# A change to a kernel

A Trainium2 kernel in raw Bass. Each change is traced through the code before it is run; then its result is given, and at the end why.

## The inputs

From the reference program:

~~~python
D_MODEL = 1024
BATCH = 1
SEQ = 1024
DEPTH = 2
GRID_W = 64
CTX_LEN = 256
BRANCH = 256
MIX_WIDTH = 4 * BRANCH
CONV_K = 3
ATT_HEADS = 4
ATT_KV_HEADS = 2
HEAD_DIM = 64
ROPE_THETA = 10000.0
Q_BLOCK = 128
HG_HEADS = 4
HG_DK = BRANCH // HG_HEADS
HG_DV = BRANCH // HG_HEADS
HG_CHUNK = 64
FN_GROUPS = 4
FN_DIM = BRANCH // FN_GROUPS
EPS = 1e-6
IN_SPLITS = (256, 256, 256, 256,
             256, 128, 128, 256,
             256, 256, 256, 256, 256,
             256, 256)
IN_COLS = 3584
DEPTH_2 = 1
N_ATTN_HEADS = 16
QK_NOPE_DIM = 64
QK_ROPE_DIM = 32
V_HEAD_DIM = 64
Q_LORA_RANK = 384
KV_LORA_RANK = 256
ATTN_SCALE = (QK_NOPE_DIM + QK_ROPE_DIM) ** -0.5
N_SSD_HEADS = 16
SSD_HEAD_DIM = 64
SSD_GROUPS = 2
HEADS_PER_GROUP = N_SSD_HEADS // SSD_GROUPS
SSD_STATE = 128
SSD_CONV = 5
SSD_CHUNK = 128
D_INNER = N_SSD_HEADS * SSD_HEAD_DIM
GN = SSD_GROUPS * SSD_STATE
XBC_WIDTH = D_INNER + 2 * GN
ATTN_WIDTH = N_ATTN_HEADS * V_HEAD_DIM
D_FF = 2816
FFN_CONV = 3
def setup_inputs(seed=0):
    out = dict(first_inputs(seed))
    for name, value in second_inputs(seed + 1).items():
        if name != "x":
            out[name + "_2"] = value
    return out
def setup_inputs(seed=0):
    import zlib
    import numpy as np
    out = dict(_drawn_inputs(seed))
    spreads = {}
    factors = {'ctx': 8.0,
     'c_ctx': 6.066,
     'q_norm_g': 8.0,
     'k_norm_g': 8.0,
     'hgrn_lb': 5.538,
     'hgrn_norm_g': 3.657,
     'ctx_2': 3.024,
     'q_norm_2': 8.0,
     'ssd_conv_b_2': 5.704,
     'ssd_d_2': 7.409,
     'ffn_conv_b_2': 8.0}
    for name, (base, spread) in spreads.items():
        noise = np.random.default_rng([zlib.crc32(name.encode()), seed]).standard_normal(out[name].shape)
        drawn = base * np.exp(spread * noise) if base else spread * noise
        out[name] = __import__('jax').numpy.asarray(drawn.astype(out[name].dtype))
    for name, factor in factors.items():
        out[name] = (out[name] * factor).astype(out[name].dtype)
    return out
~~~

## The kernel

This version passes the check below. Parts that the changes do not touch are left out, as marked.

~~~python
import numpy as np
import concourse.bass as bass
import concourse.mybir as mybir
from contextlib import ExitStack
from concourse.alu_op_type import AluOpType as ALU
ACT = mybir.ActivationFunctionType
# ... lines 7 to 12 stand in the diff
CTX, LAT = 256, 1024
T = CTX + LAT
NT, CT_, = T // P, CTX // P
BR = 256
EPS = 1e-6
HD = 64
HALF = 512
ALL_BLOCKS = [(0, CTX), (CTX, HALF), (CTX + HALF, HALF)]
# ... lines 21 to 28 left out
KF = DFF // P
NMOD = 2 * 3 * D + 6 * D
M2 = 2 * 3 * D
A_W = 0
W_SLOTS, W_BYTES = 3, KD * HALF * 4
A_A = A_W + W_SLOTS * W_BYTES
A_B = A_A + NT * D * 4
A_R = A_B + NT * D * 4
A_C = A_R + 77 * 1024
class K:
    def __init__(self, nc, dram, out):
        self.nc, self.d, self.out = nc, dram, out
        self.base = None
        self.n = 0
# ... lines 43 to 45 left out
    def sems(self, *names):
        self.n += 1
        return [self.nc.alloc_semaphore(f"{n}_{self.n}") for n in names]
# ... lines 49 to 51 left out
class Layout:
    def __init__(self, k, offset, end):
        self.k, self.o, self.end = k, offset, end
    def __call__(self, name, shape, dt=F32):
        size = int(np.prod(shape[1:])) * 4
        size = (size + 31) // 32 * 32
        assert self.o + size <= self.end, (name, self.o + size - self.end)
        t = self.k.at(name, shape, self.o, dt)
        self.o += size
        return t
class WeightStream:
    def __init__(self, k, chunks):
        self.k, self.chunks = k, chunks
        self.ring = [k.at(f"w{i}", [P, KD, HALF], A_W + i * W_BYTES) for i in range(W_SLOTS)]
        self.landed = [k.nc.alloc_semaphore(f"weights_landed{i}") for i in range(W_SLOTS)]
        self.products = k.nc.alloc_semaphore("products")
        self.count = 0
# ... lines 69 to 74 stand in the diff
        assert self.taken <= len(self.chunks)
        return range(first, first + n)
    def tile(self, c):
# ... lines 78 to 84 stand in the diff
            if c >= W_SLOTS:
                sp.wait_ge(self.products, self.end[c - W_SLOTS])
            sp.dma_start(self.tile(c), self.chunks[c][0].rearrange("(k p) n -> p k n", p=P)).then_inc(
                self.landed[c % W_SLOTS], 16)
            self.loaded += 1
    def wait(self, pe, c):
        pe.wait_ge(self.landed[c % W_SLOTS], 16 * (c // W_SLOTS + 1))
def weight_plan(d):
    plan = []
    def cols(w, a, b, step=HALF):
        for c in range(a, b, step):
            n = min(step, b - c)
            rows = w.shape[0]
# ... lines 98 to 100 left out
    for layer in range(2):
        cols(d["w_mod"][layer], 0, 3 * D)
    cols(d["w_mod_2"][0], 0, 6 * D)
    for layer in range(2):
# ... lines 105 to 115 left out
        if layer == 0:
            cols(d["dft_ctx"], 0, CTX)
        cols(d["dft_lat"], 0, LAT)
        cols(d["w_out"][layer], 0, D)
    w = d["w_in_2"][0]
    cols(w, 0, 512)
    cols(w, 512, O2_Z)
    cols(w, O2_Z, O2_XBC)
    cols(w, O2_XBC, O2_DT)
    cols(w, O2_DT, O2_DT + 32)
    cols(d["w_out_2"][0], 0, D)
    for j in range(0, DFF, 256):
        cols(d["w_up_2"][0], j, j + 256)
        cols(d["w_up_2"][0], DFF + j, DFF + j + 256)
    cols(d["w_down_2"][0], 0, D)
    return plan
def project(k, jobs):
    nc, ws, ps = k.nc, k.ws, k.ps
    evac_act, evac_dve = sems = k.sems("evacuated_by_act", "evacuated_by_dve")
    done_of = {"act": evac_act, "dve": evac_dve}
    groups, plan = [], []
    load = {"act": 0, "dve": 0}
    count = {"act": 0, "dve": 0}
    for j in jobs:
        chunks = ws.take((j["kt"] + KD - 1) // KD)
        subs = range((j["cols"] + P - 1) // P) if j["mode"] == "fm" else [0]
        mine = []
        for s in subs:
            for n, (t0, tn) in enumerate(j["toks"]):
                m = min(P, j["cols"] - s * P) if j["mode"] == "fm" else tn
# ... lines 146 to 164 left out
    with nc.Block() as block:
        @block.sync
        def _(sp):
            ws.load_until(sp, ws.taken)
        @block.tensor
        def _(pe):
            for j, chunks, mine in plan:
                for ci, c in enumerate(chunks):
                    ws.wait(pe, c)
                    w, kt = ws.tile(c), ws.chunks[c][1]
                    for g in mine:
                        if ci == 0 and g["before"]:
                            pe.wait_ge(done_of[g["before"]["by"]], g["before"]["count"])
                        for kk in range(kt):
# ... lines 179 to 185 left out
                            mm = pe.matmul(g["out"], lhs, rhs, start=(kx == 0), stop=(kx == j["kt"] - 1))
                        mm.then_inc(ws.products, 1)
        @block.scalar
        def _(act):
            for g in groups:
                if g["by"] == "act":
                    dst = g["job"]["dst"](g["sub"], g["n"])
                    act.wait_ge(ws.products, g["ready"])
                    func = ACT.Silu if g["do"] == "silu" else ACT.Copy
                    act.activation(dst, g["out"], func).then_inc(evac_act, 1)
        @block.vector
        def _(dve):
            for g in groups:
                if g["by"] == "dve":
                    dst = g["job"]["dst"](g["sub"], g["n"])
                    dve.wait_ge(ws.products, g["ready"])
                    if g["do"] == "mul":
                        dve.tensor_tensor(dst, g["out"], dst, ALU.mult).then_inc(evac_dve, 1)
                    else:
                        dve.tensor_copy(dst, g["out"]).then_inc(evac_dve, 1)
    k.done(sems)
def modulation(k):
    nc, ws, ps, d = k.nc, k.ws, k.ps, k.d
    lay = Layout(k, A_A, A_R)
# ... lines 210 to 214 left out
    chunks = ws.take(n)
    base = ws.count
    for i, c in enumerate(chunks):
        ws.end[c] = base + i + 1
# ... lines 219 to 223 left out
    def bias_of(i):
        row = i * HALF
# ... lines 226 to 228 left out
    with nc.Block() as block:
        @block.sync
        def _(sp):
            for i, name in enumerate(("c", "c_ctx", "c_2", "c_ctx_2")):
                src = d[name] if len(d[name].shape) == 1 else d[name][0]
                sp.dma_start(cond[:, i, :], src.rearrange("(k p) -> p k", p=P)).then_inc(cond_in, 16)
            ws.load_until(sp, ws.taken)
        @block.gpsimd
        def _(pool):
            for i in range(n):
                if i >= 4:
                    pool.wait_ge(summed, i - 3)
                pool.dma_start(bias[i % 4][:, :], bias_of(i)).then_inc(bias_in[i % 4], 16)
        @block.scalar
        def _(act):
            act.wait_ge(cond_in, 64)
            act.activation(act_c[:, :, :], cond[:, :, :], ACT.Silu).then_inc(silu_done, 1)
            for i in range(n):
                act.wait_ge(summed, i + 1)
                act.dma_start(d["mod"][:, i * HALF:(i + 1) * HALF], res[i % 4][:, :]).then_inc(stored[i % 4], 16)
            for i in range(4):
                act.wait_ge(stored[i], 16 * ((n - i + 3) // 4))
        @block.tensor
        def _(pe):
            pe.wait_ge(silu_done, 1)
            for i, c in enumerate(chunks):
# ... lines 255 to 258 left out
                for kk in range(KD):
                    mm = pe.matmul(ps[0:2, i % 8, :], act_c[:, s:s + 2, kk], ws.tile(c)[:, kk, :],
                                   start=(kk == 0), stop=(kk == KD - 1))
                mm.then_inc(ws.products, 1)
        @block.vector
        def _(dve):
            for i in range(n):
                dve.wait_ge(ws.products, base + i + 1)
                dve.wait_ge(bias_in[i % 4], 16 * (i // 4 + 1))
                if i >= 4:
                    dve.wait_ge(stored[i % 4], 16 * (i // 4))
                dve.tensor_tensor(res[i % 4][:, :], ps[0:2, i % 8, :], bias[i % 4][:, :],
                                  ALU.add).then_inc(summed, 1)
    k.done(sems + bias_in + stored)
def normalize(k, tiles, xt, mod_cols, gain, lay, y=None, gates=None, post=None, pre=None,
              stored=None):
    nc, ps, d = k.nc, k.ps, k.d
# ... lines 276 to 288 left out
    sems = k.sems("rows_in", "cols_in", "squared", "rooted", "dve_chain", "scaled",
                  "transposed", "evac_act", "evac_dve", "gate_ready")
    (rows_in, cols_in, squared, rooted, chain, scaled, transposed, evac_act, evac_dve, gate_ready) = sems
    x_in = k.sems(*[f"x_in{i}" for i in range(NX)])
    sems = sems + x_in
    if stored is None:
        stored = k.sems(*[f"sum_stored{i}" for i in range(NX)])
        sems = sems + stored
# ... lines 297 to 311 left out
    with nc.Block() as block:
        @block.gpsimd
        def _(pool):
            if xt is not None:
                for s in streams if mod_cols else ():
                    for j in range(2):
                        o = mod_cols[j]
                        pool.dma_start(cols[:, s, j, :], d["mod"][s, o:o + D].rearrange("(k p) -> p k", p=P)
                                       ).then_inc(cols_in, 16)
                pool.dma_start(gcol[:, :], gain.rearrange("(k p) -> p k", p=P)).then_inc(cols_in, 16)
# ... lines 322 to 395 left out
        def _(act):
# ... lines 397 to 412 left out
            for n, w in enumerate(tiles):
# ... lines 414 to 420 left out
                if xt is not None:
                    if w["res"]:
                        act.wait_ge(chain, step_ready[n, "sum2" if pre is not None else "sum"])
# ... lines 424 to 431 left out
        def _(pe):
            if xt is not None:
                for n, w in enumerate(tiles):
                    pe.wait_ge(scaled, n + 1)
                    for half in range(2):
                        if n >= 2:
                            pe.wait_ge((evac_act, evac_dve)[half], n - 1)
                        for q in range(4):
                            kk = 4 * half + q
                            mm = pe.transpose(ps[:, 4 + 2 * (n % 2) + half, q * P:(q + 1) * P],
                                              xn[n % 2][:, kk * P:(kk + 1) * P], k.ident[:, :])
                        mm.then_inc(transposed, 1)
# ... lines 444 to 475 left out
def conv_branch(k, layer, parts, yt):
    nc, d = k.nc, k.d
    cb, cc, cv, cz = parts
    lay = Layout(k, A_C - 1024, A_C)
    taps = lay("taps", [P, 2, 3])
    taps_in, chain = sems = k.sems("taps_in", "dve_chain")
    with nc.Block() as block:
        @block.sync
        def _(sp):
            for j in range(3):
                sp.dma_start(taps[:, :, j], d["conv_w"][layer, j].rearrange("(c p) -> p c", p=P)).then_inc(taps_in, 16)
            k.ws.load_until(sp, k.ws.taken)
# ... lines 488 to 508 left out
def heads_prepare(k, layer, qkv, qt, kt, v, lay):
    nc, d, ps = k.nc, k.d, k.ps
# ... lines 511 to 518 left out
    (tables_in, chain, mean_done, rooted, turned, transposed, q_out, k_out, ones_done) = sems = k.sems(
        "tables_in", "dve_chain", "mean_done", "rooted", "turned", "transposed", "q_out", "k_out", "ones_done")
    with nc.Block() as block:
        @block.sync
        def _(sp):
            for h in range(NH):
                g = d["q_norm_g"] if h < NQ else d["k_norm_g"]
                sp.dma_start(gains[:, h, :], g[layer:layer + 1, :].to_broadcast([P, HD])).then_inc(tables_in, 16)
            sp.dma_start(cos[:, :, :], d["rope1"][0].rearrange("(t p) f -> p t f", p=P)).then_inc(tables_in, 16)
            sp.dma_start(sin[:, :, :], d["rope1"][1].rearrange("(t p) f -> p t f", p=P)).then_inc(tables_in, 16)
            k.ws.load_until(sp, k.ws.taken)
        @block.gpsimd
        def _(pool):
            for g in range(2):
                src = qkv[:, :, NH * HD + g * HD:NH * HD + (g + 1) * HD]
                pool.memset(v[:, :, g, HD:2 * HD], 1.0)
                pool.tensor_copy(v[:, :, g, 0:HD], src)
                pool.tensor_copy(v[:, :, g, 2 * HD:3 * HD], src)
        @block.vector
        def _(dve):
# ... lines 539 to 556 left out
            for t in range(NT):
                x = qkv[:, t, 0:NH * HD].rearrange("p (h e) -> p h e", h=NH)
                link(dve.tensor_tensor(x, x, stat[:, t, :].unsqueeze(2).to_broadcast([P, NH, HD]), ALU.mult))
                last = dve.tensor_tensor(x, x, gains[:, :, :], ALU.mult)
                if t >= CT_:
# ... lines 562 to 571 left out
                    last = dve.tensor_tensor(x2, o2, t2[:, :, :], ALU.add)
                last.then_inc(turned, 1)
# ... lines 574 to 577 left out
        def _(act):
            act.wait_ge(mean_done, 1)
            act.activation(stat[:, :, :], stat[:, :, :], ACT.Sqrt).then_inc(rooted, 1)
            for t in range(NT):
                act.wait_ge(transposed, t + 1)
                act.copy(qt[0:HD, :, t * P:(t + 1) * P],
                         ps[0:HD, t % 2, :].rearrange("p (h c) -> p h c", h=NQ)).then_inc(q_out, 1)
        @block.tensor
        def _(pe):
            for t in range(NT):
                pe.wait_ge(turned, t + 1)
                if t >= 2:
                    pe.wait_ge(q_out, t - 1)
                    pe.wait_ge(k_out, t - 1)
                for h in range(NH):
                    o = ps[0:HD, t % 2, h * P:(h + 1) * P] if h < NQ else ps[0:HD, 4 + t % 2, (h - NQ) * P:(h - NQ + 1) * P]
# ... lines 594 to 628 stand in the diff
                r = w["row"]
                pe.wait_ge(maxed, q0[u + 1])
                if u >= 1:
                    pe.wait_ge(row_set, u)
                for i in range(w["nq"] // P):
                    mm = pe.matmul(ps[r:r + 1, 3, i * P:(i + 1) * P], mx[u % 2][:, i:i + 1], k.ident[:, :],
                                   start=True, stop=True)
                mm.then_inc(turned, 1)
# ... lines 637 to 649 stand in the diff
                if i == 0 and u >= 2:
                    pe.wait_ge(normed, u - 1)
                pe.wait_ge(exped, g + 1)
                pe.matmul(ps[:, 6 + u % 2, 0:w["nq"]], w["v"](i), pt[g % NPT][:, 0:w["nq"]],
                          start=(i == 0), stop=(i == n - 1)).then_inc(pv_done, 1)
            for i in range(units[0]["nq"] // P):
                row_scores(0, i)
            turn(0)
# ... lines 658 to 682 stand in the diff
                    act.wait_ge(st_ready, g + 1)
                    if g >= NPT:
# ... lines 685 to 692 stand in the diff
            def link(ins):
                ins.then_inc(chain, 1)
                n[0] += 1
                dve.wait_ge(chain, n[0])
            def maxima(u, i):
                w = units[u]
                dve.wait_ge(s_ready, q0[u] + i + 1)
                if i == 0 and u >= 2:
                    dve.wait_ge(turned, u - 1)
# ... lines 702 to 707 stand in the diff
                nq, bank = w["nq"], 6 + u % 2
                dve.wait_ge(pv_done, k0[u + 1])
                link(dve.reciprocal(rec[a:a + 64, 0:nq], ps[b:b + 64, bank, 0:nq]))
                if gated:
                    link(dve.tensor_tensor(rec[a:a + 64, 0:nq], rec[a:a + 64, 0:nq], w["out"], ALU.mult))
                dve.tensor_tensor(w["out"], ps[a:a + 64, bank, 0:nq], rec[a:a + 64, 0:nq],
                                  ALU.mult).then_inc(normed, 1)
                dve.wait_ge(normed, u + 1)
# ... lines 716 to 721 stand in the diff
    k.done(sems)
LEVELS = [64, 32, 16, 8, 4, 2, 1]
NL = len(LEVELS)
def recurrence_gates(k, layer, direction, fx, key, lay):
    nc, d = k.nc, k.d
    e = [lay(f"e{i}", [P, T]) for i in range(2)]
    m = [lay(f"m{i}", [P, T]) for i in range(2)]
# ... lines 729 to 731 left out
    lb_in, chain, done = sems = k.sems("lb_in", "dve_chain", "act_done")
# ... lines 733 to 736 left out
        def _(sp):
            if LB:
                for j in range(2):
                    sp.dma_start(lbp[:, j, :], d["hgrn_lb"][direction, j].rearrange("(c p) -> p c", p=P)
                                 ).then_inc(lb_in, 16)
            k.ws.load_until(sp, k.ws.taken)
# ... lines 743 to 807 left out
def recurrence(k, direction, q, key, a, v, o, outputs, lay):
    nc, ps, d = k.nc, k.ps, k.d
# ... lines 810 to 816 left out
    S = [lay(f"s{i}", [P, 2, HD]) for i in range(2)]
# ... lines 818 to 831 left out
    with nc.Block() as block:
        @block.sync
        def _(sp):
            sp.dma_start(masks[:, :, :], d["level_masks"][direction]).then_inc(masks_in, 16)
            k.ws.load_until(sp, k.ws.taken)
# ... lines 837 to 854 left out
        def _(act):
            for u, t in enumerate(order):
# ... lines 857 to 864 left out
                ins.then_inc(exped, 1)
# ... lines 866 to 871 left out
                if u >= 1:
                    act.wait_ge(s_ready, u)
                act.copy(ket[:, :], ps[:, 4, 0:BR]).then_inc(ket_out, 1)
        @block.vector
        def _(dve):
# ... lines 877 to 884 left out
            def scale(u, t):
                qs, ks = q[:, :, t * P:(t + 1) * P], key[:, :, t * P:(t + 1) * P]
                dve.wait_ge(exped, u + 1)
# ... lines 888 to 900 left out
            def finish(u, t):
# ... lines 902 to 916 left out
                dve.wait_ge(s_ready, u + 1)
# ... lines 918 to 938 left out
        def _(pe):
            scales = 0
            for u, t in enumerate(order):
# ... lines 942 to 946 left out
                for c in range(2):
                    mm = pe.transpose(ps[:, 4, c * P:(c + 1) * P], ke[:, c, :], k.ident[:, :])
                mm.then_inc(ke_t, 1)
                if want[u]:
                    scales += 2
                    pe.wait_ge(scaled, scales)
                    for l in range(NL + 1):
# ... lines 954 to 956 left out
                        for h in range(4):
# ... lines 958 to 966 left out
                            mm = pe.matmul(ps[:, 2 * (g % 2) + par, o0:o0 + P], x, y, start=True, stop=True)
                        if half:
                            mm.then_inc(products, 1)
# ... lines 970 to 972 left out
                for h in range(4):
                    c, p0 = h // 2, (h % 2) * HD
                    mm = pe.matmul(ps[p0:p0 + HD, 5, c * HD:(c + 1) * HD], ket[:, h * HD:(h + 1) * HD],
                                   v[:, t, h * HD:(h + 1) * HD], start=True, stop=True)
                mm.then_inc(s_ready, 1)
                if want[u]:
# ... lines 979 to 981 left out
                    for h in range(4):
# ... lines 983 to 985 left out
                        mm = pe.matmul(out, qe[j % 2][p0:p0 + HD, c, :], S[u % 2][p0:p0 + HD, c, :], start=False, stop=True)
                    mm.then_inc(o_ready, 1)
    k.done(sems)
def recurrence_norm(k, layer, o, yt, t_from, lay):
    nc, ps, d = k.nc, k.ps, k.d
# ... lines 991 to 993 left out
    gain_in, chain, mean_done, rooted, transposed, evacuated = sems = k.sems(
        "gain_in", "dve_chain", "mean_done", "rooted", "transposed", "evacuated")
    k_scaled = [0]
    groups = [(0, 2), (2, 4), (6, 4)] if t_from == 0 else [(2, 4), (6, 4)]
    with nc.Block() as block:
        @block.sync
        def _(sp):
            sp.dma_start(gain[:, :], d["hgrn_norm_g"][layer].rearrange("(c p) -> p c", p=P)).then_inc(gain_in, 16)
            k.ws.load_until(sp, k.ws.taken)
# ... lines 1003 to 1029 left out
        def _(act):
            st = stat[:, t_from:NT, :]
            act.wait_ge(mean_done, 1)
            act.activation(st, st, ACT.Sqrt).then_inc(rooted, 1)
        @block.tensor
        def _(pe):
            pe.wait_ge(chain, k_scaled[0])
            for g, (t0, tn) in enumerate(groups):
                for c in range(2):
                    for i in range(tn):
                        mm = pe.transpose(ps[:, 2 * g + c, i * P:(i + 1) * P], o[:, t0 + i, c * P:(c + 1) * P],
                                          k.ident[:, :])
                    mm.then_inc(transposed, 1)
    k.done(sems)
def fourier_channels(k, fu, z, lay):
    nc, ps, d = k.nc, k.ps, k.d
# ... lines 1046 to 1049 left out
        def _(sp):
            sp.dma_start(tab[:, :, :], d["dft_channels"]).then_inc(tab_in, 16)
            k.ws.load_until(sp, k.ws.taken)
        @block.tensor
        def _(pe):
            pe.wait_ge(tab_in, 16)
            for t in range(NT):
                if t >= 4:
                    pe.wait_ge(out_act, t - 3)
                    pe.wait_ge(out_dve, t - 3)
                for c in range(2):
                    pe.matmul(ps[:, 2 * (t % 4) + c, 0:2 * P], fu[:, c, t * P:(t + 1) * P], tab[:, :, :],
                              start=True, stop=True).then_inc(ready, 1)
        @block.scalar
        def _(act):
            for t in range(NT):
                act.wait_ge(ready, 2 * t + 1)
                act.copy(z[:, t, :, 0:P], ps[:, 2 * (t % 4), 0:2 * P].rearrange("p (a b) -> p a b", a=2)
                         ).then_inc(out_act, 1)
        @block.vector
        def _(dve):
            for t in range(NT):
                dve.wait_ge(ready, 2 * t + 2)
                dve.tensor_copy(z[:, t, :, P:2 * P], ps[:, 2 * (t % 4) + 1, 0:2 * P].rearrange("p (a b) -> p a b", a=2)
                                ).then_inc(out_dve, 1)
    k.done(sems)
def mixer_layer(k, layer, XT, YT):
# ... lines 1077 to 1083 left out
    def fm(cols, dst, do, toks, ct0=0):
        return dict(mode="fm", x=x, kt=KD, cols=cols, toks=toks, do=do,
                    dst=lambda s, n: dst(s + ct0)[:, toks[n][0]:toks[n][0] + toks[n][1]])
    def tm(cols, dst, do, toks):
        return dict(mode="tm", x=x, kt=KD, cols=cols, toks=toks, do=do, dst=dst)
    lay = Layout(k, A_R, A_C - 1024)
    parts = [lay(n, [P, 2, T]) for n in ("cb", "cc", "cv", "cz")]
    def conv_dst(i):
        return lambda s: parts[i + s // 2][:, s % 2, :]
    project(k, [fm(HALF, conv_dst(0), "copy", ALL_BLOCKS),
# ... lines 1094 to 1117 stand in the diff
    project(k, [fm(BR, lambda c: q[:, c, :], "silu", ALL_BLOCKS),
                tm(BR, lambda s, n: v[:, n, :], "copy", all_tiles),
                fm(BR, lambda c: YT[:, 4 + c, :], "silu", ALL_BLOCKS)])
    for direction in range(2):
        project(k, [fm(BR, lambda c: a[:, c, :], "copy", ALL_BLOCKS)])
        recurrence_gates(k, layer, direction, a, key, Layout(k, lay.o, A_C))
        recurrence(k, direction, q, key, a, v, o, range(nt0, NT), Layout(k, lay.o, A_C))
    recurrence_norm(k, layer, o, YT, nt0, Layout(k, lay.o, A_C))
    lay = Layout(k, A_R, A_C)
    fu, z = lay("fu", [P, 2, T]), lay("z", [P, NT, 2, BR])
# ... lines 1128 to 1146 left out
    nc, ps, d = k.nc, k.ps, k.d
# ... lines 1148 to 1153 left out
    (in_, squared, mean_done, rooted, chain, scaled, transposed, out_act, out_dve) = sems = k.sems(
        "tables_in", "squared", "mean_done", "rooted", "dve_chain", "scaled", "transposed", "out_act", "out_dve")
    with nc.Block() as block:
        @block.sync
        def _(sp):
            sp.dma_start(cs[:, 0, :, :], d["rope2_tm"][0].rearrange("(t p) f -> p t f", p=P)).then_inc(in_, 16)
            sp.dma_start(cs[:, 1, :, :], d["rope2_tm"][1].rearrange("(t p) f -> p t f", p=P)).then_inc(in_, 16)
            sp.dma_start(gq[:, :], d["q_norm_2"][0].rearrange("(c p) -> p c", p=P)).then_inc(in_, 16)
            sp.dma_start(gkv[:, :], d["kv_norm_2"][0].rearrange("(c p) -> p c", p=P)).then_inc(in_, 16)
            k.ws.load_until(sp, k.ws.taken)
# ... lines 1164 to 1233 left out
def query_rope(k, cqT, qr, lay, lay2):
    nc, ps, d = k.nc, k.ps, k.d
# ... lines 1236 to 1239 left out
    tab_in, w_in0, w_in1, ready, used, done, chain = sems = k.sems(
        "tables_in", "w_plain_in", "w_swapped_in", "ready", "w_used", "turned", "dve_chain")
    with nc.Block() as block:
# ... lines 1243 to 1254 left out
        def _(pe):
            for g in range(4):
                pe.wait_ge(w_in0, 16 * (g + 1))
                pe.wait_ge(w_in1, 16 * (g + 1))
                for b in range(2):
# ... lines 1260 to 1262 left out
                    for i in range(2):
                        for c in range(3):
                            mm = pe.matmul(ps[:, 2 * (j % 2) + i, :], w[i][:, c, :], cqT[:, c, b * HALF:(b + 1) * HALF],
                                           start=(c == 0), stop=(c == 2))
                        mm.then_inc(ready, 1)
# ... lines 1268 to 1281 left out
def pair_projections(k, p, cqT, ckvT, krT, qr, Q, Kt, V, wts):
    nc, ps, d = k.nc, k.ps, k.d
# ... lines 1284 to 1286 left out
    with nc.Block() as block:
        @block.sync
        def _(sp):
            for dst, src in ((wq, "wq_nope"), (wk, "wk_nope"), (wv, "wv")):
                sp.dma_start(dst[:, :, :], d[src][:, p * P:(p + 1) * P].rearrange("(c p) n -> p c n", p=P)
                             ).then_inc(w_in, 16)
            k.ws.load_until(sp, k.ws.taken)
        @block.tensor
        def _(pe):
            pe.wait_ge(w_in, 48)
            for b in range(2):
# ... lines 1298 to 1300 left out
                mm.then_inc(q_ready, 1)
            for b, (t0, tn) in enumerate(ALL_BLOCKS):
# ... lines 1303 to 1305 left out
                mm.then_inc(k_ready, 1)
            for t in range(NT):
# ... lines 1308 to 1310 left out
                if t % 4 == 3 or t == NT - 1:
                    mm.then_inc(v_ready, 1)
        @block.scalar
        def _(act):
            for b in range(2):
                act.wait_ge(q_ready, b + 1)
                act.copy(Q[0][0:64, b * HALF:(b + 1) * HALF], ps[0:64, b, :])
                act.copy(Q[1][64:128, b * HALF:(b + 1) * HALF], ps[64:128, b, :])
            for b, (t0, tn) in enumerate(ALL_BLOCKS[:2]):
                act.wait_ge(k_ready, b + 1)
                act.copy(Kt[0][0:64, t0:t0 + tn], ps[0:64, 2 + b, 0:tn])
                act.copy(Kt[1][64:128, t0:t0 + tn], ps[64:128, 2 + b, 0:tn])
        @block.vector
        def _(dve):
# ... lines 1325 to 1328 left out
            if p == 0:
# ... lines 1330 to 1333 left out
                dve.memset(Kt[1][32:64, :], 0.0).then_inc(out_dve, 1)
# ... lines 1335 to 1351 left out
        def _(sp):
            for dst, src in moves:
                sp.dma_start(dst, src).then_inc(moved, 16)
            sp.wait_ge(moved, 16 * len(moves))
            k.ws.load_until(sp, k.ws.taken)
def ssd_conv(k, j0, raw, conv, xs, bt, ct, btm, lay):
    nc, ps, d = k.nc, k.ps, k.d
    taps = lay("taps", [P, 6, 4])
    taps_in, chain, convolved, activated, transposed, out_act, out_dve = sems = k.sems(
        "taps_in", "dve_chain", "convolved", "activated", "transposed", "out_act", "out_dve")
    groups = [(0, 4), (4, 4), (8, 2)]
    turned = [j for j in range(4) if j0 + j < 10]
# ... lines 1364 to 1373 left out
        def _(sp):
            for i in range(5):
                sp.dma_start(taps[:, i, :], d["ssd_conv_w_2"][0, i, j0 * P:(j0 + 4) * P].rearrange("(c p) -> p c", p=P)
                             ).then_inc(taps_in, 16)
            sp.dma_start(taps[:, 5, :], d["ssd_conv_b_2"][0, j0 * P:(j0 + 4) * P].rearrange("(c p) -> p c", p=P)
                         ).then_inc(taps_in, 16)
            k.ws.load_until(sp, k.ws.taken)
# ... lines 1381 to 1434 left out
ND = 32
def ssd_decays(k, dt, w_end, tot, eac, ac, dta, tri, skip, lay):
    nc, ps, d = k.nc, k.ps, k.d
# ... lines 1438 to 1441 left out
    in_, chain, acts, sums = sems = k.sems("rows_in", "dve_chain", "act_done", "sums")
    mark = {}
    with nc.Block() as block:
# ... lines 1445 to 1465 left out
            mark["end"] = link(dve.tensor_tensor(t2[:, :, :], ps[:, 1, 0:N].rearrange("p (t c) -> p t c", t=NT),
                                                 ac[:, :, :], ALU.subtract))
# ... lines 1468 to 1470 left out
        def _(sp):
            sp.dma_start(bias[:, :], d["ssd_dt_bias_2"].rearrange("a b c -> a (b c)").to_broadcast([P, ND])).then_inc(in_, 16)
            sp.dma_start(alog[:, :], d["ssd_a_log_2"].rearrange("a b c -> a (b c)").to_broadcast([P, ND])).then_inc(in_, 16)
            sp.dma_start(tri[:, :, :], d["tri"]).then_inc(in_, 16)
            sp.dma_start(skip[:, :], d["ssd_d_2"][0:1, :].to_broadcast([P, NH2])).then_inc(in_, 16)
            k.ws.load_until(sp, k.ws.taken)
# ... lines 1477 to 1489 left out
        def _(pe):
# ... lines 1491 to 1495 left out
            mm.then_inc(sums, 1)
# ... lines 1497 to 1499 left out
def ssd_scan(k, direction, xs, bt, ct, btm, dt, dta, tri, w_end, tot, eac, ac, y, skip, lay):
    nc, ps, d = k.nc, k.ps, k.d
    order = [0, 1] + list(range(CT_, NT)) if direction == 0 else [1, 0] + list(range(NT - 1, CT_ - 1, -1))
    xw = [lay(f"xw{i}", [P, D]) for i in range(2)]
    S = [lay(f"s{i}", [P, D]) for i in range(2)]
    tmp = lay("tmp", [P, HALF])
    if direction == 0:
        xd = [lay(f"xd{i}", [P, D]) for i in range(2)]
        cb = lay("cb", [P, 2, P])
        E = [lay(f"e{i}", [P, 4, P]) for i in range(2)]
# ... lines 1510 to 1522 left out
    with nc.Block() as block:
        @block.sync
        def _(sp):
            k.ws.load_until(sp, k.ws.taken)
# ... lines 1527 to 1546 left out
        def _(pe):
            for u, t in enumerate(order):
# ... lines 1549 to 1561 left out
                if dr == 0 and t >= CT_:
                    for g in range(2):
# ... lines 1564 to 1567 left out
                        def sums(m):
# ... lines 1569 to 1577 left out
                            mm.then_inc(a_ready, 1)
                        def diag(m):
# ... lines 1580 to 1589 left out
                            mm.then_inc(diag_done, 1)
# ... lines 1591 to 1597 left out
        def _(dve):
# ... lines 1599 to 1606 left out
            for u, t in enumerate(order):
# ... lines 1608 to 1624 left out
                for g in range(2):
                    sl = slice(g * HALF, (g + 1) * HALF)
                    s0, s1 = S[u % 2][:, sl], S[(u + 1) % 2][:, sl]
# ... lines 1628 to 1630 left out
                if dr == 0 and t >= CT_:
                    for g in range(2):
# ... lines 1633 to 1639 left out
                        def cap(m):
                            w, q = divmod(m, 2)
                            nq = quad(i, g, w, q)
                            dve.wait_ge(a_ready, nq + 1)
                            if nq >= 2:
                                dve.wait_ge(diag_done, nq - 1)
# ... lines 1646 to 1650 left out
                        def mask(m):
                            w, q = divmod(m, 2)
                            nq = quad(i, g, w, q)
                            dve.wait_ge(exped, nq + 1)
# ... lines 1655 to 1671 left out
        def _(act):
            if dr == 0:
                for m in range(len(lat_units) * 8):
                    act.wait_ge(capped, m + 1)
                    act.activation(E[m % 2][:, :, :], E[m % 2][:, :, :], ACT.Exp).then_inc(exped, 1)
    k.done(sems)
def ffn_up(k, XT, G, lay):
    nc, ws, ps, d = k.nc, k.ws, k.ps, k.d
# ... lines 1680 to 1682 left out
    chunks = ws.take(KF)
# ... lines 1684 to 1690 left out
    (taps_in, padded, gate_out, chain, convolved, activated, done) = sems = k.sems(
        "taps_in", "padded", "gate_out", "dve_chain", "convolved", "activated", "done")
# ... lines 1693 to 1695 left out
    with nc.Block() as block:
        @block.sync
        def _(sp):
            for i in range(3):
                sp.dma_start(taps[:, i, :], d["ffn_conv_w_2"][0, i].rearrange("(c p) -> p c", p=P)).then_inc(taps_in, 16)
            sp.dma_start(taps[:, 3, :], d["ffn_conv_b_2"][0].rearrange("(c p) -> p c", p=P)).then_inc(taps_in, 16)
            ws.load_until(sp, ws.taken)
        @block.tensor
        def _(pe):
            for jj in range(KF // 2):
                for which in range(2):
                    c = chunks[2 * jj + which]
                    ws.wait(pe, c)
                    for i in range(2):
# ... lines 1710 to 1712 left out
                        for b in range(2):
                            for kk in range(KD):
                                mm = pe.matmul(ps[:, 4 * (j % 2) + 2 * which + b, :], ws.tile(c)[:, kk, i * P:(i + 1) * P],
                                               XT[:, kk, CTX + b * HALF:CTX + (b + 1) * HALF],
                                               start=(kk == 0), stop=(kk == KD - 1))
                        mm.then_inc(ws.products, 1)
        @block.gpsimd
        def _(pool):
            for i in range(2):
                pool.memset(g_raw[i][:, 0:1], 0.0)
                pool.memset(g_raw[i][:, LAT + 1:LAT + 2], 0.0).then_inc(padded, 1)
# ... lines 1724 to 1767 left out
        def _(sp):
            sp.dma_start(k.ident[:, :], k.d["ident"]).then_inc(in_, 16)
            sp.wait_ge(in_, 16)
    k.done(sems)
def checkpoint(k, n):
    pass
def build_program(nc, d, out):
    k = K(nc, d, out)
    k.base = (nc.sbuf_base + 31) // 32 * 32
    with ExitStack() as ctx:
        k.ps = ctx.enter_context(nc.psum_tensor("ps", [P, 8, HALF], F32))
        k.ident = k.at("ident", [P, P], A_C)
        k.ws = WeightStream(k, weight_plan(d))
        k.out_stored = k.sems("out_stored0", "out_stored1", "out_stored2")
        k.buf = [k.at("buf_a", [P, KD, T], A_A), k.at("buf_b", [P, KD, T], A_B)]
        scratch = lambda: Layout(k, A_R, A_C)
        ctx.enter_context(nc.allow_non_contiguous_dma(reason="vectors of 1024 laid out over the partitions"))
        first(k)
        modulation(k)
        def rows(name, t):
            a = d[name]
            a = a[0] if len(a.shape) == 3 else a
            t0 = t if name.startswith("ctx") else t - CT_
            return a[t0 * P:(t0 + 1) * P, :]
        def tile(t, src, res=False, store=None, yt=None):
            return dict(t=t, stream=int(t < CT_), src=rows(src, t), res=res, yt=t if yt is None else yt,
# ... lines 1794 to 1804 left out
def second_block(k, XA, rows, tile):
# ... lines 1806 to 1808 left out
    def x(kx, t0, tn):
        return XA[:, kx, t0:t0 + tn]
    lay = Layout(k, A_R, A_C)
    tail = lambda: Layout(k, A_B + 32 * 1024, A_R)
    attnT = k.at("attn_t", [P, KD, LAT], A_B)
    qr = lay("qr", [P, 4, LAT])
# ... lines 1815 to 1820 stand in the diff
    query_rope(k, cqT, qr, Layout(k, after, A_C), tail())
    lay = Layout(k, after, A_C)
    Kt = [lay(f"kt{i}", [P, T]) for i in range(2)]
    Q = [lay(f"q{i}", [P, LAT]) for i in range(2)]
    V = lay("v", [P, NT, 3 * HD])
    end = lay.o
    lw = tail()
    wts = [lw("wq", [P, 3, P]), lw("wk", [P, 2, P]), lw("wv", [P, 2, P])]
# ... lines 1829 to 1842 stand in the diff
    spill(k, [(d["attn"].rearrange("(c p) t -> p c t", p=P), attnT[:, :, :]),
              (d["z"].rearrange("(t p) n -> p t n", p=P), z[:, :, :])])
    lay = Layout(k, A_R, A_C)
    xs = lay("xs", [P, NT, D])
    bt, ct, btm = lay("bt", [P, 2, T]), lay("ct", [P, 2, T]), lay("btm", [P, NT, 2 * P])
    taps_lay = lay.o
    raw, conv = k.at("xbc_raw", [P, 4, T], A_B), k.at("xbc_conv", [P, 4, T], A_B + 4 * T * 4)
    for j0 in range(0, 12, 4):
        project(k, [dict(mode="fm", x=x, kt=KD, cols=HALF, toks=ALL_BLOCKS, do="copy",
# ... lines 1852 to 1863 left out
    lay = Layout(k, A_R + KD * T * 4, A_C)
# ... lines 1865 to 1878 left out
    lay = Layout(k, A_R, A_C)
# ... lines 1880 to 1891 left out
    normalize(k, final, None, None, None, Layout(k, A_R, A_C), y=down, gates=M2 + 5 * D,
              post=d["ffn_post_norm_2"][0], stored=k.out_stored)
def constants():
# ... lines 1895 to 1914 left out
    row, col = np.arange(LAT) // 64, np.arange(LAT) % 64
    f1 = (np.float32(10000.0) ** (-np.arange(16, dtype=np.float32) / np.float32(16))).astype(np.float32)
    row, col = row.astype(np.float32), col.astype(np.float32)
# ... lines 1918 to 1953 left out
~~~

## The check

Each version is built for the chip and then run in the instruction-level simulator with its race detector on. The run must end, and the outputs must be finite and agree with the reference within bounds. A version can fail by a data race, a semaphore race, a deadlock, NaN or inf, wrong values, a read of memory that it has not written, or a refusal by the build. The simulator fills memory that was never written with NaN and refuses most reads of bytes that still belong to an earlier tile.

## Change 1, to the kernel above

~~~diff
--- before.py
+++ after.py
@@ -7,6 +7,7 @@
 AX = mybir.AxisListType
 F32 = mybir.dt.float32
 U32 = mybir.dt.uint32
+F32R = mybir.dt.float32r
 P = 128
 D = 1024
 KD = D // P
@@ -69,6 +70,7 @@
         self.end = {}
         self.loaded = 0
         self.taken = 0
+        self.held = False
     def take(self, n):
         first = self.taken
         self.taken += n
@@ -78,7 +80,7 @@
         _, kt, cols = self.chunks[c]
         return self.ring[c % W_SLOTS][:, 0:kt, 0:cols]
     def load_until(self, sp, last):
-        while self.loaded < min(last + W_SLOTS, len(self.chunks)):
+        while self.loaded < min(last + (0 if self.held else W_SLOTS), len(self.chunks)):
             c = self.loaded
             if c >= W_SLOTS and c - W_SLOTS not in self.end:
                 break
@@ -594,35 +596,66 @@
                     mm = pe.transpose(o, qkv[:, t, h * HD:(h + 1) * HD], k.ident[:, :])
                 mm.then_inc(transposed, 1)
     k.done(sems)
-def attention(k, units, lay, scale, gated):
+def attention(k, units, lay, lay2, scale, gated):
     nc, ps = k.nc, k.ps
     NPT = 3
-    pt = [lay(f"pt{i}", [P, HALF]) for i in range(NPT)]
-    mx = [lay(f"mx{i}", [P, 4]) for i in range(2)]
-    rec = lay("rec", [P, HALF])
-    (s_ready, maxed, turned, row_set, st_ready, exped, pv_done, chain, normed) = sems = k.sems(
-        "row_scores", "row_maxed", "max_turned", "max_row_set", "scores", "probs", "pv", "dve_chain", "normed")
+    kh = [lay(f"k_high{i}", [P, T], F32R) for i in range(2)]
+    kl = [lay(f"k_low{i}", [P, T], F32R) for i in range(2)]
+    qh = [lay(f"q_high{i}", [P, HALF], F32R) for i in range(2)]
+    ql = [lay(f"q_low{i}", [P, HALF], F32R) for i in range(2)]
+    pt = [lay2(f"pt{i}", [P, HALF]) for i in range(NPT)]
+    mx = [lay2(f"mx{i}", [P, 4]) for i in range(2)]
+    rec = lay2("rec", [P, HALF])
+    (k_high, k_low, q_high, q_low, s_ready, maxed, turned, row_high, row_set, st_ready, exped, pv_done, chain,
+     normed) = sems = k.sems("k_high", "k_low", "q_high", "q_low", "row_scores", "row_maxed", "max_turned",
+                             "max_row_high", "max_row_set", "scores", "probs", "pv", "dve_chain", "normed")
     U = len(units)
     q0, k0 = [0], [0]
     for u in units:
         q0.append(q0[-1] + u["nq"] // P)
         k0.append(k0[-1] + u["nk"] // P)
+    last_of = {w["kid"]: u for u, w in enumerate(units)}
     with nc.Block() as block:
         @block.sync
         def _(sp):
             k.ws.load_until(sp, k.ws.taken)
+        @block.gpsimd
+        def _(pool):
+            seen = -1
+            for u, w in enumerate(units):
+                kid = w["kid"]
+                if kid != seen:
+                    seen = kid
+                    a, b = w["rows_max"]
+                    if kid >= 2:
+                        pool.wait_ge(st_ready, k0[last_of[kid - 2] + 1])
+                    pool.tensor_copy(kh[kid % 2][a:b, :], w["k"][a:b, :]).then_inc(k_high, 1)
+                    pool.wait_ge(k_high, kid + 1)
+                    pool.tensor_tensor(kl[kid % 2][a:b, :], w["k"][a:b, :], kh[kid % 2][a:b, :].bitcast(F32),
+                                       ALU.subtract).then_inc(k_low, 1)
+                a, b = w["rows"]
+                nq = w["nq"]
+                if u >= 2:
+                    pool.wait_ge(st_ready, k0[u - 1])
+                pool.tensor_copy(qh[u % 2][a:b, 0:nq], w["q"][a:b, :]).then_inc(q_high, 1)
+                pool.wait_ge(q_high, u + 1)
+                pool.tensor_tensor(ql[u % 2][a:b, 0:nq], w["q"][a:b, :], qh[u % 2][a:b, 0:nq].bitcast(F32),
+                                   ALU.subtract).then_inc(q_low, 1)
         @block.tensor
         def _(pe):
             def row_scores(u, i):
                 w = units[u]
                 r0, r1 = w["rows"]
                 g = q0[u] + i
+                if i == 0:
+                    pe.wait_ge(k_high, w["kid"] + 1)
+                    pe.wait_ge(q_high, u + 1)
                 if g >= 1:
                     pe.wait_ge(maxed, g)
                 for b in range(0, w["nk"], HALF):
                     n = min(HALF, w["nk"] - b)
-                    mm = pe.matmul(ps[:, b // HALF, 0:n], w["q"][r0:r1, i * P:(i + 1) * P],
-                                   w["k"][r0:r1, b:b + n], start=True, stop=True)
+                    mm = pe.matmul(ps[:, b // HALF, 0:n], qh[u % 2][r0:r1, i * P:(i + 1) * P],
+                                   kh[w["kid"] % 2][r0:r1, b:b + n], start=True, stop=True)
                 mm.then_inc(s_ready, 1)
             def turn(u):
                 w = units[u]
@@ -637,13 +670,19 @@
             def scores(u, i):
                 w = units[u]
                 r0, r1 = w["rows_max"]
-                g = k0[u] + i
+                g, nq = k0[u] + i, w["nq"]
                 if i == 0:
+                    pe.wait_ge(k_low, w["kid"] + 1)
+                    pe.wait_ge(q_low, u + 1)
                     pe.wait_ge(row_set, u + 1)
                 if g >= 2:
                     pe.wait_ge(exped, g - 1)
-                pe.matmul(ps[:, 4 + g % 2, 0:w["nq"]], w["k"][r0:r1, i * P:(i + 1) * P], w["q"][r0:r1, :],
-                          start=True, stop=True).then_inc(st_ready, 1)
+                o = ps[:, 4 + g % 2, 0:nq]
+                keys = slice(i * P, (i + 1) * P)
+                hi, lo = kh[w["kid"] % 2][r0:r1, keys], kl[w["kid"] % 2][r0:r1, keys]
+                pe.matmul(o, hi, qh[u % 2][r0:r1, 0:nq], start=True, stop=False)
+                pe.matmul(o, hi, ql[u % 2][r0:r1, 0:nq], start=False, stop=False)
+                pe.matmul(o, lo, qh[u % 2][r0:r1, 0:nq], start=False, stop=True).then_inc(st_ready, 1)
             def pv(u, i):
                 w = units[u]
                 g, n = k0[u] + i, w["nk"] // P
@@ -658,25 +697,23 @@
             for u, w in enumerate(units):
                 n = w["nk"] // P
                 ahead = list(range(units[u + 1]["nq"] // P)) if u + 1 < U else []
+                to_turn = u + 1 < U
                 for i in range(n):
                     scores(u, i)
                     if i >= 1:
                         pv(u, i - 1)
-                    if ahead and i % 2 == 1:
+                    if ahead and (i in (2, 4, 6) or i == 7):
                         row_scores(u + 1, ahead.pop(0))
+                    elif not ahead and to_turn:
+                        turn(u + 1)
+                        to_turn = False
                 pv(u, n - 1)
                 for i in ahead:
                     row_scores(u + 1, i)
-                if u + 1 < U:
+                if to_turn:
                     turn(u + 1)
         @block.scalar
         def _(act):
-            def row(u):
-                w = units[u]
-                r = w["row"]
-                act.wait_ge(turned, u + 1)
-                act.mul(w["q"][r:r + 1, :], ps[r:r + 1, 3, 0:w["nq"]], -1.0).then_inc(row_set, 1)
-            row(0)
             for u, w in enumerate(units):
                 for i in range(w["nk"] // P):
                     g = k0[u] + i
@@ -685,8 +722,6 @@
                         act.wait_ge(pv_done, g - NPT + 1)
                     act.activation(pt[g % NPT][:, 0:w["nq"]], ps[:, 4 + g % 2, 0:w["nq"]], ACT.Exp,
                                    scale=scale).then_inc(exped, 1)
-                if u + 1 < U:
-                    row(u + 1)
         @block.vector
         def _(dve):
             n = [0]
@@ -702,6 +737,19 @@
                 nb = (w["nk"] + HALF - 1) // HALF
                 src = ps[:, 0:nb, :].rearrange("p a b -> p (a b)")[:, 0:w["nk"]]
                 dve.tensor_reduce(mx[u % 2][:, i:i + 1], src, AX.X, ALU.max).then_inc(maxed, 1)
+            def row(u):
+                w = units[u]
+                r, nq = w["row"], w["nq"]
+                dve.wait_ge(turned, u + 1)
+                if u >= 2:
+                    dve.wait_ge(st_ready, k0[u - 1])
+                dve.wait_ge(q_low, u + 1)
+                dve.tensor_scalar(qh[u % 2][r:r + 1, 0:nq], ps[r:r + 1, 3, 0:nq], -1.0, None, ALU.mult
+                                  ).then_inc(row_high, 1)
+                dve.wait_ge(row_high, u + 1)
+                dve.scalar_tensor_tensor(ql[u % 2][r:r + 1, 0:nq], ps[r:r + 1, 3, 0:nq], -1.0,
+                                         qh[u % 2][r:r + 1, 0:nq].bitcast(F32), ALU.mult, ALU.subtract
+                                         ).then_inc(row_set, 1)
             def normalise(u):
                 w = units[u]
                 a, b = (64, 0) if w["odd"] else (0, 64)
@@ -716,6 +764,7 @@
             for u, w in enumerate(units):
                 for i in range(w["nq"] // P):
                     maxima(u, i)
+                row(u)
                 if u >= 1:
                     normalise(u - 1)
             normalise(U - 1)
@@ -1094,24 +1143,25 @@
                 dict(fm(HALF, conv_dst(2), "copy", ALL_BLOCKS), silu_from=2)])
     conv_branch(k, layer, [p for p in parts], YT)
     lay = Layout(k, A_R, A_C)
+    spare = lambda: Layout(k, (A_A if YT is k.buf[0] else A_B) + 4 * T * 4, (A_B if YT is k.buf[0] else A_R))
     qt, kt = lay("qt", [P, 4, T]), lay("kt", [P, 2, T])
     v = lay("v", [P, NT, 2, 3 * HD])
     scratch = lay.o
     qkv = lay("qkv", [P, NT, HALF])
     project(k, [tm(HALF, lambda s, n: qkv[:, n, :], "copy", all_tiles),
                 fm(BR, lambda c: YT[:, 2 + c, :], "silu", ALL_BLOCKS)])
-    heads_prepare(k, layer, qkv, qt, kt, v, lay)
+    heads_prepare(k, layer, qkv, qt, kt, v, spare())
     units = []
     for h in range(4):
         g = h // 2
         for t0, tn in blocks:
-            nk, s0 = (CTX, 0) if t0 == 0 else (T, 0)
+            nk = CTX if t0 == 0 else T
             units.append(dict(
-                rows=(0, HD), rows_max=(0, HD + 1), row=HD, odd=h % 2, nq=tn, nk=nk,
-                q=qt[:, h, t0:t0 + tn], k=kt[:, g, s0:s0 + nk],
+                rows=(0, HD), rows_max=(0, HD + 1), row=HD, odd=h % 2, nq=tn, nk=nk, kid=g,
+                q=qt[:, h, t0:t0 + tn], k=kt[:, g, :],
                 v=(lambda i, g=g, h=h: v[:, i, g, (h % 2) * HD:(h % 2) * HD + P]),
                 out=YT[(h % 2) * HD:(h % 2 + 1) * HD, 2 + g, t0:t0 + tn]))
-    attention(k, units, Layout(k, scratch, A_C), HD ** -0.5, True)
+    attention(k, units, Layout(k, scratch, A_C), spare(), HD ** -0.5, True)
     lay = Layout(k, A_R, A_C)
     q, a, key = (lay(n, [P, 2, T]) for n in ("q", "a", "key"))
     v, o = lay("v", [P, NT, BR]), lay("o", [P, NT, BR])
@@ -1815,6 +1865,7 @@
     cqT, ckvT, krT = lay("cq_t", [P, 3, LAT]), lay("ckv_t", [P, 2, T]), lay("kr_t", [P, T])
     after = lay.o
     raw = lay("raw", [P, NT, O2_Z])
+    k.ws.held = True
     project(k, [dict(mode="tm", x=x, kt=KD, cols=n, toks=all_tiles, do="copy",
                      dst=lambda s, t, o=o, n=n: raw[:, t, o:o + n]) for o, n in ((0, HALF), (HALF, O2_Z - HALF))])
     latents_prepare(k, raw, cqT, ckvT, krT, lay, tail())
@@ -1829,14 +1880,16 @@
     for p in range(NH2 // 2):
         pair_projections(k, p, cqT, ckvT, krT, qr, Q, Kt, V, wts)
         units = []
+        ring_room = Layout(k, A_W, A_A)
         for odd in range(2):
             for b in range(2):
                 units.append(dict(
                     rows=(0, P) if odd else (0, 96), rows_max=(0, P) if odd else (0, 97), row=32 if odd else 96,
-                    odd=odd, nq=HALF, nk=T, q=Q[odd][:, b * HALF:(b + 1) * HALF], k=Kt[odd][:, :],
+                    odd=odd, nq=HALF, nk=T, q=Q[odd][:, b * HALF:(b + 1) * HALF], k=Kt[odd][:, :], kid=odd,
                     v=(lambda i, odd=odd: V[:, i, odd * HD:odd * HD + P]),
                     out=attnT[odd * HD:(odd + 1) * HD, p, b * HALF:(b + 1) * HALF]))
-        attention(k, units, Layout(k, end, A_C), 96 ** -0.5, False)
+        attention(k, units, ring_room, Layout(k, end, A_C), 96 ** -0.5, False)
+    k.ws.held = False
     z = k.at("z", [P, LAT // P, D], A_R)
     project(k, [dict(mode="tm", x=x, kt=KD, cols=HALF, toks=lat_tiles, do="silu",
                      dst=lambda s, t, b=b: z[:, t, b * HALF:(b + 1) * HALF]) for b in range(2)])
~~~

### Trace

1. The diff, in order.
- `F32R` names a dtype. `WeightStream.held` changes the look-ahead of `load_until` from 3 chunks to 0.
- `attention` gets `lay2`, tiles kh, kl, qh, ql (two each, F32R), a Pool block that fills them, and semaphores k_high, k_low, q_high, q_low, row_high.
- `row_scores` uses high parts only (banks 0-2). `scores` becomes three matmuls into bank 4+g%2.
- The loop turns unit u+1 early, into bank 3.
- ACT's `row` is removed and DVE's `row` is added, writing row r of qh and ql.
- `mixer_layer` moves the scratch of `heads_prepare`, plus pt/mx/rec, to `spare()`.
- `second_block` sets `held` before its first `project`, places the split tiles at `Layout(k, A_W, A_A)`, and clears `held` after the pairs.

2. Space in `mixer_layer`. A_R to A_C is 77*1024 = 78848 bytes. qt 20480, kt 10240 and v 15360 sum to 46080, which leaves 32768. The splits take 4*5120 + 4*2048 = 28672, so they fit, over the dead qkv. `spare()` has 40960-20480 = 20480 bytes: pt 6144, mx 64 and rec 2048 give 8256. `heads_prepare` formerly fitted behind qkv in 78848-66560 = 12288, so it fits in 20480. The spare bytes are YT chunks 4 to 7. Chunk 4 is first written by the later `fm(BR, lambda c: YT[:, 4 + c, :], "silu"` project, and attention's out is chunk 2+g. No overlap is printed.

3. Does Pool overwrite qh too early? For u=2 it waits `st_ready, k0[1]`, the end of unit 0's scores. The signal is on the third matmul, and matmuls complete in program order. For the last unit the value is k0[U-2+1], again unit U-2. Only kids 0 and 1 exist, so kh and kl are never recycled within a call. The low parts follow `pool.wait_ge(q_high, u + 1)`, so the read of qh is ordered across the Q7 cores.

4. Row write. For the odd head of the second block, row 32 lies inside rows (0,128), so Pool also writes it. DVE waits `turned, u + 1` (row_scores(u) finished earlier on PE) and `q_low, u + 1` (Pool finished), then writes qh, waits row_high, and writes ql. PE waits row_set. For even heads row 96 is outside Pool's rows and DVE supplies it. The `scalar_tensor_tensor` has one PSUM and one SBUF tensor input, which is legal. Values: (-max) - high = low, and if the key row is 1, its low part is 0. The lines setting that key row are partly omitted.

5. Could the early turn deadlock? With n=10 and four ahead, row scores fall at i = 2, 4, 6, 7 and the turn at 8. With two ahead they fall at 2 and 4, and the turn at 5. With n=2 they all come after the loop. DVE's order is maxima(u), row(u), normalise(u-1). normalise(u-1) needs pv_done k0[u], and those pv are issued before scores(u,0). turn(u+1) waits row_set u+1, already needed by scores(u,0). row(u+1) waits st_ready k0[u], already reached. There is no cycle. In the last unit, `to_turn` is False.

6. PSUM: bank 3 is rewritten only after row_set; banks 0-2 after `maxed, g`; banks 4/5 after exped g-1. The three matmuls form one group with start only on the first, and no other group opens in that bank between them. With ACT's row gone, its `turned` wait is taken over by DVE's.

7. The ring as scratch. `ring_room` starts at A_W. Offsets: kh0 0, kh1 5120, kl0 10240, kl1 15360, qh 20480 and 22528, ql 24576 and 26624, end 28672. Slots are 8*512*4 = 16384 bytes. So slot 0 (0-16384) and slot 1's first 12288 bytes are overwritten. Slot 2 starts at 32768 and is untouched.

8. Is a live weight in the ring? Let t be the chunks taken before `second_block`. The preceding `project` ran `load_until(sp, t)` with held False, so it issued loads up to t+2, provided `end` is known for c-3 ≤ t-1, all taken chunks. The planning lines that set it are left out, but the ring cannot advance without it. Then `held = True` comes, and the first project takes only t and t+1: 512 columns and 160 (O2_Z = 384+256+32 = 672). Chunk t+2 is the first z chunk. The new minimum only prevents further loads; it does not undo this one. Its consumer is the z project, after all eight pairs.

9. In which slot does it sit? Modulation has 6+6+12 = 24 chunks. A mixer layer takes conv 2, qkv 1, gate 1, recurrence 3, directions 2, which is 9. The Fourier input and gate are 256 columns each: 2 if separate (their project is left out). dft_lat has 2 column pieces; with cosine and sine rows over 1024 positions kt=16, hence 4 chunks. dft_ctx adds 1 in layer 0, w_out 2. This gives 18 and 17, so t = 59. Chunk 61 is in slot 61%3 = 1. If the Fourier columns were one chunk, t = 57 and chunk 59 would sit in slot 2, safe. The omitted plan lines decide; eleven omitted lines suit one line for `w` and separate `cols` calls for each part, conv's 1024 in one call.

10. With slot 1, who orders the load against Pool? The load increments landed[1], and the only wait for that value is `ws.wait(pe, c)` in the z project. Pool's waits in attention are st_ready, k_high and q_high. Nothing in the printed attention or earlier blocks waits for chunk 61's value of landed[1]. The Trainium skill's page on DMA bandwidth and descriptors states that the only ordering is the completion semaphore, not the queue. So no printed wait names the DMA write of slot 1 before Pool's writes of kl1 and qh. qh[0] is written by unit 0 of the first pair. Were the load long finished, z would still be multiplied by remains of qh and ql: finite and wrong.

11. Resume after `held = False`: chunk 62 goes to slot 2 and chunk 63 to slot 0, after the attention blocks closed. During the pairs loaded = t+3 exceeds taken = t+2, so nothing is issued into the ring.

12. Weighing: the attention protocol, spaces and banks close. The fault is the preloaded z chunk under `ring_room`. It is certain if its slot is 0 or 1, and the count points to slot 1. It should be met first as an unordered DMA write against Pool's write, ahead of the wrong z values. The remaining doubt is the omitted chunk plan, since slot 2 would be spared.

Verdict before the run: it fails with a data race (chance of passing: 32 in 100).

### Result

The version read memory that it had not written, or went out of bounds.

~~~text
RuntimeError: Attempt to read data for sbuf tensor w1_3_51 (id: 8) accessed memory that's potentially conflicting with
  - k_low1_406_20297 (line 46, 
~~~

## Trying a fix

Steps 8 to 10 found it: `w1` at 16384 holds the preloaded z chunk, and `k_low1` at 15360 to 20480 covers its start; the message is cut after line 46. The look-ahead must stop before `second_block`, while layer 1 still has more than three chunks to take.

~~~diff
--- before.py
+++ after.py
@@ -1174,4 +1174,5 @@
         recurrence(k, direction, q, key, a, v, o, range(nt0, NT), Layout(k, lay.o, A_C))
     recurrence_norm(k, layer, o, YT, nt0, Layout(k, lay.o, A_C))
+    k.ws.held = layer == 1
     lay = Layout(k, A_R, A_C)
     fu, z = lay("fu", [P, 2, T]), lay("z", [P, NT, 2, BR])
~~~

From there each block of layer 1 loads only chunks already taken, so the latents project ends with every loaded chunk used and no load open. The z chunk is loaded after `held = False`, over the split tiles. No space total changes. The left-out Fourier and output projects must load through `load_until`, which is likely. The failing read came after the attention blocks, so they seem sound; a later value error is the remaining risk. Chance of passing: 88 in 100.

The patched version passed the check.

The run confirms that the read is no longer refused; the patched version was not run on a chip. The patch cures the fault, but gives up the look-ahead earlier than needed. "more than three chunks to take" is false: one left is enough, since the last chunk loaded before the hold is then at most t+1, which the latents project takes. The later `k.ws.held = True` is now redundant.

## Why change 1 failed

The rule that decides the case is the stated check's: most reads of bytes that belong to another tile are refused, and this read was. Before the change the ring was never lent out, and `sp.wait_ge(self.products, self.end[c - W_SLOTS])` kept each load behind the last use of its slot. The writes of Pool and DVE to the split tiles have no such guard. By the code a chip would be harmed too: unless the load landed after those writes, the z project would multiply by attention remains (not run).

The trace in hindsight. Steps 7 to 9 reached the cause. The slot in step 9 rests on left-out plan lines; the name `w1` in the message bears it out. Step 12 chose the wrong kind: "It should be met first as an unordered DMA write against Pool's write". Step 10 rested this on finding no printed wait that names the load, and the run reported no such race.

What did not depend on a missing wait was the later read by the z project, unless the DMA landed only after Pool's last writes in the eighth pair. The stated check refuses that read, so it was the event to expect. Step 10 treated it only as "finite and wrong".

Step 3 also errs. For the last unit, `pool.wait_ge(st_ready, k0[u - 1])` gives `k0[U-2]`, the end of unit U-3, not "k0[U-2+1], again unit U-2". The buffer has index u % 2, so unit U-3 is the right one and the conclusion stands.

To carry over. When a prefetch ring is lent out as scratch, count what was already prefetched before the hold takes effect and find each such chunk's later reader. If the bytes are overwritten through another tile and not reloaded, this checker refuses most reads of them even when the prefetch itself raises no race.
